# Input normalisation divided between VectorE and GpSimd, with startup loads reordered, one head epilogue moved later, and the final residual add moved to VectorE

A Trainium2 kernel in raw Bass, reviewed for correctness before it was run.

## The reference

~~~python
import jax, jax.numpy as jnp
from jax import lax
import numpy as np
D_MODEL = 1024
BATCH = 1
SEQ = 1024
DEPTH = 1
D_CONV = D_MODEL // 2
D_ATTN = D_MODEL - D_CONV
D_MIX = D_CONV + D_ATTN
HEAD_DIM = 64
N_HEADS = D_ATTN // HEAD_DIM
CONV_GROUPS = D_CONV // HEAD_DIM
CONV_WIDTH = 3
ROPE_DIM = HEAD_DIM // 4
ROPE_THETA = 500000.0
N_IDX_HEADS = 8
IDX_DIM = 64
TOPK_MAX = 256
Q_BLOCK = 128
EPS = 1e-6
kernel_name = "hybrid_conv_dsa_parallel_heads"
SPLIT_SIZES = [D_CONV, D_CONV, D_CONV, D_CONV,
               D_ATTN, D_ATTN, D_ATTN, D_ATTN,
               N_IDX_HEADS * IDX_DIM, IDX_DIM, N_IDX_HEADS]
D_IN = sum(SPLIT_SIZES)
def rmsnorm(x, gain):
    xf = x.astype(jnp.float32)
    inv = lax.rsqrt(jnp.mean(xf * xf, axis=-1, keepdims=True) + EPS)
    return (xf * inv).astype(x.dtype) * gain
def group_rmsnorm(y, gain, n_groups):
    shp = y.shape
    yg = y.reshape(shp[:-1] + (n_groups, shp[-1] // n_groups)).astype(jnp.float32)
    inv = lax.rsqrt(jnp.mean(yg * yg, axis=-1, keepdims=True) + EPS)
    return (yg * inv).reshape(shp).astype(y.dtype) * gain
def rope_partial(x, positions):
    half = ROPE_DIM // 2
    inv_freq = ROPE_THETA ** (-jnp.arange(half, dtype=jnp.float32) / half)
    ang = positions.astype(jnp.float32)[..., None] * inv_freq
    cos = jnp.cos(ang)[:, :, None, :]
    sin = jnp.sin(ang)[:, :, None, :]
    xr = x[..., :ROPE_DIM].astype(jnp.float32)
    x1, x2 = xr[..., :half], xr[..., half:]
    rot = jnp.concatenate([x1 * cos - x2 * sin, x1 * sin + x2 * cos], axis=-1).astype(x.dtype)
    return jnp.concatenate([rot, x[..., ROPE_DIM:]], axis=-1)
def short_conv_mixer(b_gate, c_gate, u, conv_w, conv_b):
    s = c_gate * u
    L = s.shape[1]
    sp = jnp.pad(s, ((0, 0), (CONV_WIDTH - 1, 0), (0, 0)))
    conv = conv_b + sum(conv_w[j] * sp[:, j:j + L, :] for j in range(CONV_WIDTH))
    return b_gate * conv
def dsa_sparse_attention(q, k, v, q_idx, k_idx, w_idx):
    Bsz, L = q.shape[0], q.shape[1]
    topk = min(TOPK_MAX, L // 4)
    n_blocks = L // Q_BLOCK
    idx_scale = IDX_DIM ** -0.5
    att_scale = HEAD_DIM ** -0.5
    key_pos = jnp.arange(L)
    gather = jax.vmap(lambda kb, ib: kb[ib])
    def block(i):
        t0 = i * Q_BLOCK
        q_b = lax.dynamic_slice_in_dim(q, t0, Q_BLOCK, axis=1)
        qi_b = lax.dynamic_slice_in_dim(q_idx, t0, Q_BLOCK, axis=1)
        wi_b = lax.dynamic_slice_in_dim(w_idx, t0, Q_BLOCK, axis=1)
        tq = t0 + jnp.arange(Q_BLOCK)
        dots = jnp.einsum('bqhd,bsd->bqhs', qi_b, k_idx) * idx_scale
        score = jnp.einsum('bqh,bqhs->bqs', wi_b.astype(jnp.float32),
                           jax.nn.relu(dots).astype(jnp.float32))
        causal = key_pos[None, :] <= tq[:, None]
        score = jnp.where(causal[None], score, -jnp.inf)
        _, sel = lax.top_k(score, topk)
        valid = sel <= tq[None, :, None]
        k_sel = gather(k, sel)
        v_sel = gather(v, sel)
        logits = jnp.einsum('bqhd,bqkhd->bqhk', q_b, k_sel).astype(jnp.float32) * att_scale
        logits = jnp.where(valid[:, :, None, :], logits, -jnp.inf)
        p = jax.nn.softmax(logits, axis=-1).astype(v.dtype)
        return jnp.einsum('bqhk,bqkhd->bqhd', p, v_sel)
    outs = lax.map(block, jnp.arange(n_blocks))
    return jnp.transpose(outs, (1, 0, 2, 3, 4)).reshape(Bsz, L, N_HEADS * HEAD_DIM)
def hybrid_layer(x, c, positions, w_ada, b_ada, norm_in, w_in, conv_w, conv_b,
                 gn_conv, gn_attn, w_out):
    Bsz, L, _ = x.shape
    mod = jax.nn.silu(c) @ w_ada + b_ada
    shift, scale, gate = jnp.split(mod, 3, axis=-1)
    h = rmsnorm(x, norm_in) * (1.0 + scale[:, None, :]) + shift[:, None, :]
    proj = h @ w_in
    cuts = [int(v) for v in np.cumsum(SPLIT_SIZES)[:-1]]
    (cb, cc, cu, cz, aq, ak, av, az, iq, ik, iw) = jnp.split(proj, cuts, axis=-1)
    y_conv = short_conv_mixer(cb, cc, cu, conv_w, conv_b)
    y_conv = group_rmsnorm(y_conv, gn_conv, CONV_GROUPS) * jax.nn.silu(cz)
    q = rope_partial(aq.reshape(Bsz, L, N_HEADS, HEAD_DIM), positions)
    k = rope_partial(ak.reshape(Bsz, L, N_HEADS, HEAD_DIM), positions)
    v = av.reshape(Bsz, L, N_HEADS, HEAD_DIM)
    q_idx = rope_partial(iq.reshape(Bsz, L, N_IDX_HEADS, IDX_DIM), positions)
    k_idx = rope_partial(ik[:, :, None, :], positions)[:, :, 0, :]
    w_idx = iw * (N_IDX_HEADS ** -0.5)
    y_attn = dsa_sparse_attention(q, k, v, q_idx, k_idx, w_idx)
    y_attn = group_rmsnorm(y_attn, gn_attn, N_HEADS) * jax.nn.silu(az)
    y = jnp.concatenate([y_conv, y_attn], axis=-1) @ w_out
    return x + gate[:, None, :] * y
def setup_inputs(seed: int = 0) -> dict:
    key = jax.random.key(seed)
    ks = jax.random.split(key, 14)
    f32 = jnp.float32
    x = jax.random.normal(ks[0], (BATCH, SEQ, D_MODEL), f32)
    c = jax.random.normal(ks[1], (BATCH, D_MODEL), f32)
    offsets = jax.random.randint(ks[2], (BATCH, 1), 0, 1024, dtype=jnp.int32)
    positions = (jnp.arange(SEQ, dtype=jnp.int32)[None, :] + offsets).astype(jnp.int32)
    w_ada = jax.random.normal(ks[3], (D_MODEL, 3 * D_MODEL), f32) * (0.5 * D_MODEL ** -0.5)
    b_ada = jax.random.normal(ks[4], (3 * D_MODEL,), f32) * 0.1
    norm_in = 1.0 + 0.05 * jax.random.normal(ks[5], (D_MODEL,), f32)
    w_in = jax.random.normal(ks[6], (D_MODEL, D_IN), f32) * (D_MODEL ** -0.5)
    conv_w = jax.random.normal(ks[7], (CONV_WIDTH, D_CONV), f32) * (CONV_WIDTH ** -0.5)
    conv_b = jax.random.normal(ks[8], (D_CONV,), f32) * 0.02
    gn_conv = 1.0 + 0.05 * jax.random.normal(ks[9], (D_CONV,), f32)
    gn_attn = 1.0 + 0.05 * jax.random.normal(ks[10], (D_ATTN,), f32)
    w_out = jax.random.normal(ks[11], (D_MIX, D_MODEL), f32) * (D_MIX ** -0.5)
    norm_f = 1.0 + 0.05 * jax.random.normal(ks[12], (D_MODEL,), f32)
    return {"x": x, "c": c, "positions": positions, "w_ada": w_ada, "b_ada": b_ada,
            "norm_in": norm_in, "w_in": w_in, "conv_w": conv_w, "conv_b": conv_b,
            "gn_conv": gn_conv, "gn_attn": gn_attn, "w_out": w_out, "norm_f": norm_f}
def reference(x, c, positions, w_ada, b_ada, norm_in, w_in, conv_w, conv_b,
              gn_conv, gn_attn, w_out, norm_f):
    h = x
    for _ in range(DEPTH):
        h = hybrid_layer(h, c, positions, w_ada, b_ada, norm_in, w_in, conv_w, conv_b,
                         gn_conv, gn_attn, w_out)
    return rmsnorm(h, norm_f)
_drawn_inputs = setup_inputs
def setup_inputs(seed=0):
    import zlib
    import numpy as np
    out = dict(_drawn_inputs(seed))
    spreads = {}
    factors = {'conv_b': 8.0, 'gn_conv': 7.071, 'gn_attn': 7.071}
    for name, (base, spread) in spreads.items():
        noise = np.random.default_rng([zlib.crc32(name.encode()), seed]).standard_normal(out[name].shape)
        drawn = base * np.exp(spread * noise) if base else spread * noise
        out[name] = __import__('jax').numpy.asarray(drawn.astype(out[name].dtype))
    for name, factor in factors.items():
        out[name] = (out[name] * factor).astype(out[name].dtype)
    return out
~~~

## The kernel before

This version passed the check below.

Parts that the change does not touch are left out, as marked.

~~~python
from contextlib import ExitStack
import numpy as np
import concourse.bass as bass
from concourse import mybir
P = 128
D = 1024
S = 1024
KT = D // P
NB = S // P
HD = 64
NH = 8
NIH = 8
NT = 4
ROPE = 16
TOPK = 256
ROUND = 8
HALF = 512
EPS = 1e-6
IDX_SCALE = float(HD) ** -0.5 * float(NIH) ** -0.5
ATT_SCALE = float(HD) ** -0.5
TAKEN = -3.0e38
FUTURE = -3.3e38
BIG = 1.0e30
MAGIC = 1.5 * 2.0 ** 23
PI = 3.1415925
# ... lines 26 to 29 left out
ALU = mybir.AluOpType
ACT = mybir.ActivationFunctionType
V_C, V_NORM, V_BSH, V_BSC = 0, 8, 16, 24
V_CW, V_CB, V_GC, V_GA = 32, 44, 48, 52
V_FREQ, V_SIGN, V_EPS, V_COLS = 56, 57, 58, 64
# ... lines 35 to 41 left out
UNITS = ([("ik", 0)] + [("aq", t) for t in range(NT)] + [("iq", t) for t in range(NT)]
         + [("ak", t) for t in range(NT)] + [("av", t) for t in range(NT)]
         + [(s, t) for t in range(NT) for s in ("cc", "cu", "cb", "cz")] + [("az", t) for t in range(NT)])
NU = len(UNITS)
UNIT = {u: n for n, u in enumerate(UNITS)}
STARTS = {s: 512 * i for i, s in enumerate(("cb", "cc", "cu", "cz", "aq", "ak", "av", "az", "iq"))}
NRAW = 2
# ... lines 49 to 55 left out
        ("cc", 0): [("vt", 2)],
        ("cu", 0): [("vt", 3)],
    }
    for t in range(NT):
        n = UNIT[("cz", t)] + 1
        after.setdefault(UNITS[n], []).append(("cn", t))
    out = []
    for n, u in enumerate(UNITS):
        out.append(("unit", n))
        out += after.get(u, [])
    return out
SCHEDULE = schedule()
EARLY = UNIT[("av", 0)]
SPLITS = {("unit", UNIT[("iq", 1)]): "aq", ("unit", UNIT[("ak", 1)]): "iq", ("unit", UNIT[("cc", 0)]): "ak"}
SCORES_IN = {UNIT[("ak", 3)]: (2, 8), UNIT[("av", 0)]: (4, 0), UNIT[("av", 1)]: (6, 0)}
HL_POOL = (2, 5)
IDX_BLOCKS = range(TOPK // P, NB)
NI = len(IDX_BLOCKS)
HALVINGS = 10
SUMS_AFTER = {2: 0, 4: 1, 6: 2, 7: 3}
NPROB = 3
Y_ORDER = [(0, 0), (1, 0), (0, 1), (1, 1)] + [(b, part) for b in range(2, NB) for part in range(2)]
Y_AT = {y: n for n, y in enumerate(Y_ORDER)}
PV_LAG = 2
OUT_TILES = {1: (3,), 2: (4,), 3: (5,), 4: (6,), 5: (7,), 6: (0, 1), 7: (2,)}
def build(nc, a):
    with ExitStack() as ctx:
        base = 16512
        used = [0]
        def at(name, shape, dt, kb):
            off = base + int(kb * 1024)
            assert off % 32 == 0
            return nc.alloc_sbuf_tensor_at(name, shape, dt, offset=off)
        def sem(name):
            return ctx.enter_context(nc.semaphore(name))
        arena = ctx.enter_context(nc.sbuf_tensor("arena", [P, 207 * 256], F32))
        hH = at("hH", [P, KT, S], F32R, 0)
        hL = at("hL", [P, KT, S], F32R, 32)
        wo = at("wo", [P, KT, D], F32, 32)
        raw = at("raw", [P, NRAW, KT, P], F32, 64)
        wH = at("wH", [P, 2, KT, P], F32R, 76)
        wL = at("wL", [P, 2, KT, P], F32R, 84)
# ... lines 98 to 133 left out
        T = {"iq": Tiq, "aq": Taqk, "ak": Taqk}
# ... lines 135 to 145 left out
        V = at("V", [P, NB, NT, 3 * HD], F32, 113)
# ... lines 147 to 170 left out
        bgate = at("bgate", [P, D], F32, 84)
        xe = at("xe", [P, 2, D], F32, 113)
        oe = at("oe", [P, 2, D], F32, 121)
        te = at("te", [P, 2, D], F32, 129)
        ps = ctx.enter_context(nc.psum_tensor("ps", [P, 8, HALF], F32))
        def two(b):
            return ps[:, b:b + 2, :].rearrange("p b n -> p (b n)")
        dx = nc.dram_tensor("rope_x", [3, NH, ROPE, S], F32).ap()
        dp = nc.dram_tensor("rope_partner", [3, NH, ROPE, S], F32).ap()
        dr = nc.dram_tensor("rope_rotated", [3, NH, ROPE, S], F32).ap()
        dqk = nc.dram_tensor("qk_halves", [2, 2, NT, P, S], F32).ap()
        s_const = sem("s_const"); s_pos = sem("s_pos")
        s_x = [sem(f"s_x{t}") for t in range(NB)]
        s_wa = [sem(f"s_wa{i}") for i in range(4)]
        s_ones = sem("s_ones"); s_csilu = sem("s_csilu"); s_sumsq = sem("s_sumsq")
        s_var = sem("s_var"); s_std = sem("s_std"); s_xn = sem("s_xn")
        s_xtp = sem("s_xtp"); s_xt = sem("s_xt")
        s_acc = sem("s_acc"); s_modp = sem("s_modp")
        s_h = sem("s_h"); s_hH = sem("s_hH"); s_hL = sem("s_hL"); s_hLp = sem("s_hLp")
        s_red = sem("s_red"); s_trig = sem("s_trig"); s_tab = sem("s_tab")
        s_raw = [sem(f"s_raw{i}") for i in range(NRAW)]
        s_wH = sem("s_wH"); s_wL = sem("s_wL")
        s_unit = sem("s_unit"); s_evac = sem("s_evac")
        s_iwt = sem("s_iwt"); s_iw = sem("s_iw")
        s_cx = sem("s_cx"); s_rot = sem("s_rot"); s_back = sem("s_back"); s_bounce = sem("s_bounce")
        s_kiH = sem("s_kiH"); s_kiL = sem("s_kiL"); s_kidup = sem("s_kidup")
        s_splH = sem("s_splH"); s_splL = sem("s_splL")
        s_spill = [sem("s_spill0"), sem("s_spill1")]
        s_idx = sem("s_idx"); s_relu = sem("s_relu"); s_score = sem("s_score")
        s_caus = sem("s_caus"); s_round = sem("s_round"); s_mask = sem("s_mask")
        s_range = sem("s_range"); s_halve = sem("s_halve"); s_count = sem("s_count"); s_need = sem("s_need")
# ... lines 202 to 214 left out
        s_gacc = sem("s_gacc"); s_gp = sem("s_gp"); s_gate = sem("s_gate"); s_nf = sem("s_nf"); s_bg = sem("s_bg")
        s_yH = sem("s_yH"); s_yL = sem("s_yL"); s_op = sem("s_op"); s_og = sem("s_og")
        s_xe = [sem("s_xe0"), sem("s_xe1")]
        s_res = sem("s_res"); s_fsq = sem("s_fsq"); s_fv = sem("s_fv"); s_fs = sem("s_fs")
        s_fin = sem("s_fin")
        s_out = [sem("s_out0"), sem("s_out1")]
        own_act = sem("own_act"); own_dve = sem("own_dve"); own_pool = sem("own_pool")
        SECT = {"aq": 0, "iq": 1, "ak": 2}
        NBOUNCE = 6
# ... lines 224 to 233 left out
        MAXIMA, SUMS = -1, -2
        ST = []
# ... lines 236 to 244 left out
        ST_AT = {u[:3]: n for n, u in enumerate(ST)}
        PV = [u for u in ST if u[1] >= 0]
        PV_AT = {u[:3]: n for n, u in enumerate(PV)}
# ... lines 248 to 257 left out
        @block.sync
        def _(sp):
            sp.dma_start(vec[:], a["vecs"]).then_inc(s_const, 16)
            sp.dma_start(identF[:], a["ident_f"]).then_inc(s_const, 16)
            sp.dma_start(pairs[:], a["pairs"]).then_inc(s_const, 16)
            sp.dma_start(identB[:], a["ident_b"]).then_inc(s_const, 16)
            def load(n):
                if NRAW <= n < NU + NRAW:
                    sp.wait_ge(s_wL, n - NRAW + 1)
                if n == 0:
                    sp.dma_start(raw[:, 0, :, 0:72], a["w_ik"]).then_inc(s_raw[0], 16)
                else:
                    sp.dma_start(raw[:, n % NRAW, :, :], a["w_units"][n - 1]).then_inc(s_raw[n % NRAW], 16)
            w_ada = a["w_ada"].rearrange("(k p) n -> k p n", p=P)
            for kt in range(KT):
                if kt == 3:
                    for t in range(NB):
                        sp.dma_start(xin[:, t, :], a["x"][0, P * t:P * t + P, :]).then_inc(s_x[t], 16)
                if kt >= 4:
                    sp.wait_ge(s_acc, kt - 3)
                sp.dma_start(wa[kt % 4][:], w_ada[kt, :, 0:2 * D]).then_inc(s_wa[kt % 4], 16)
                if kt in (3, 4):
                    load(kt - 3)
            for n in range(2, NRAW):
                load(n)
            sp.wait_ge(s_hL, KT - len(HL_POOL))
            sp.wait_ge(s_hLp, len(HL_POOL))
            sp.dma_start(posi[:], a["positions"][0:1, :].broadcast_to([P, S])).then_inc(s_pos, 16)
            def rope_out(sec):
                sp.wait_ge(s_evac, UNIT[(sec, NT - 1)] + 1)
                k = SECT[sec]
                for odd in range(2):
                    b = HD * odd
                    for (lo, n, dst, to) in ((0, 16, dx, 0), (0, 8, dp, 8), (8, 8, dp, 0)):
                        sp.dma_start(dst[k, odd::2, to:to + n, :].rearrange("t r s -> r t s"),
                                     T[sec][b + lo:b + lo + n, :, :]).then_inc(s_bounce, 16)
                sp.wait_ge(s_bounce, 16 * NBOUNCE * (k + 1) + 32 * k)
                sp.wait_ge(s_back, 16 if k == 0 else 16 + 32 * k)
                sp.dma_start(cx[:], dx[k].rearrange("h r s -> (h r) s")).then_inc(s_cx, 16)
                sp.dma_start(cs[:], dp[k].rearrange("h r s -> (h r) s")).then_inc(s_cx, 16)
# ... lines 298 to 305 left out
            def spill(sec):
                for t in range(NT):
                    m = NT * SECT[sec] + t
                    sp.wait_ge(s_splH, m + 1)
                    sp.wait_ge(s_splL, m + 1)
                    for half, src in enumerate((hlH[m % 2], hlL[m % 2])):
                        if sec == "iq":
                            for odd in range(2):
                                sp.dma_start(iqs[HD * half:HD * half + HD, 2 * t + odd, :].bitcast(F32),
                                             src[HD * odd:HD * odd + HD, :].bitcast(F32)).then_inc(s_spill[m % 2], 16)
                        else:
                            sp.dma_start(dqk[("aq", "ak").index(sec), half, t], src[:].bitcast(F32)).then_inc(s_spill[m % 2], 32)
            for kind, n in SCHEDULE:
                if kind != "unit":
                    continue
                if n + NRAW < NU:
                    load(n + NRAW)
                if UNITS[n] == ("aq", 0):
                    sp.wait_ge(s_evac, 1)
                    sp.wait_ge(s_tab, 1)
                    sp.dma_start(cx[0:16, :], Tik[0:16, :]).then_inc(s_cx, 16)
                    sp.dma_start(cs[0:8, :], Tik[8:16, :]).then_inc(s_cx, 16)
                    sp.dma_start(cs[8:16, :], Tik[0:8, :]).then_inc(s_cx, 16)
                    sp.wait_ge(s_rot, 1)
                    sp.dma_start(Tik[0:16, :], cx[0:16, :]).then_inc(s_back, 16)
                if UNITS[n] == ("aq", 2):
                    sp.wait_ge(s_kiH, 1)
                    sp.dma_start(iks1[HD:P, :].bitcast(F32), iks1[0:HD, :].bitcast(F32)).then_inc(s_kidup, 16)
                    sp.wait_ge(s_kiL, 1)
                    sp.dma_start(iks2[HD:P, :].bitcast(F32), iks2[0:HD, :].bitcast(F32)).then_inc(s_kidup, 16)
                sec, t = UNITS[n]
                if sec in SECT and t == NT - 1:
                    rope_out(sec)
                if UNITS[n] in (("iq", 0), ("ak", 0), ("av", 2)):
# ... lines 340 to 347 left out
            for h in range(NH):
                if h == 2:
                    sp.wait_ge(s_unit, NU)
                if h >= 3:
                    sp.wait_ge(s_st, PV_AT[(h - 3, 1, NB - 1)] + 1)
# ... lines 353 to 370 left out
            for b in range(2):
                sp.dma_start(xe[:, b, :], a["x"][0, P * b:P * b + P, :]).then_inc(s_xe[b], 16)
            for b in range(NB):
                sp.wait_ge(s_fin, b + 1)
                sp.dma_start(a["out"][0, P * b:P * b + P, :], oe[:, b % 2, :]).then_inc(s_out[b % 2], 16)
                if b + 2 < NB:
                    sp.wait_ge(s_res, b + 1)
                    sp.dma_start(xe[:, b % 2, :], a["x"][0, P * (b + 2):P * (b + 3), :]).then_inc(s_xe[b % 2], 16)
            for i in range(2):
                sp.wait_ge(s_out[i], 16 * (NB // 2))
        @block.tensor
        def _(pe):
            pe.wait_ge(s_const, 16 * 4)
            for kt in range(KT):
                if kt == 0:
                    pe.wait_ge(s_xn, NB)
                if kt >= 4:
                    pe.wait_ge(s_xt, kt - 3)
                for t in range(NB):
                    mm = pe.transpose(two(2 * (kt % 4))[:, P * t:P * t + P], xin[:, t, P * kt:P * kt + P], identF[:])
                mm.then_inc(s_xtp, 1)
            pe.wait_ge(s_acc, KT)
            pe.wait_ge(s_ones, 1)
            pe.wait_ge(s_xt, KT)
            for j in range(2 * KT):
                mm = pe.matmul(ps[:, 0, j:j + 1], acc[:, P * j:P * j + P], onesF[:], start=(j == 0), stop=True,
                               skip_group_check=True)
            mm.then_inc(s_modp, 1)
            def unit(n):
                m = 72 if n == 0 else P
                pe.wait_ge(s_wH, n + 1)
# ... lines 402 to 408 left out
                for half in range(2):
                    out = ps[0:m, 2 * (n % 2) + half, :]
                    cols = slice(HALF * half, HALF * half + HALF)
                    for kt in range(KT):
                        if n == 0 and half == 0:
                            pe.wait_ge(s_hH, kt + 1)
                            if kt in HL_POOL:
# ... lines 416 to 421 left out
                        at_step = KT * half + kt + 1
                        while b and at_step > first and scored * (2 * KT - first) < 2 * NIH * (at_step - first):
                            index_scores(b + scored // NIH, scored % NIH)
                            scored += 1
# ... lines 426 to 468 left out
            def logits(h, x):
# ... lines 470 to 474 left out
                if u == 0:
                    pe.wait_ge(s_evac, NU)
                if u >= 2:
                    pe.wait_ge(s_mx, u - 1)
# ... lines 479 to 582 left out
            for b in range(2, NB):
                pe.wait_ge(s_og, b - 1)
                out_part(b, 0)
                out_part(b, 1)
        @block.scalar
        def _(act):
            A = nc.scalar.activation
            act.wait_ge(s_const, 16 * 4)
            A(csilu, vec[:, V_C:V_C + KT], ACT.Silu).then_inc(s_csilu, 1)
            for t in range(NB):
                act.wait_ge(s_x[t], 16)
                if t >= 4:
                    act.wait_ge(s_sumsq, t - 3)
                A(two(2 * (t % 4)), xin[:, t, :], ACT.Square, accum_out=sumsq[:, t:t + 1]).then_inc(s_sumsq, 1)
            act.wait_ge(s_var, 1)
            A(rstd, sumsq, ACT.Sqrt).then_inc(s_std, 1)
            for kt in range(KT):
                act.wait_ge(s_xtp, kt + 1)
                A(xT[:, kt, :], two(2 * (kt % 4)), ACT.Copy).then_inc(s_xt, 1)
            def split_high(n):
                act.wait_ge(s_raw[n % NRAW], 16 * (n // NRAW + 1))
                if n >= 2:
                    act.wait_ge(s_unit, n - 1)
                m = 72 if n == 0 else P
                A(wH[:, n % 2, :, 0:m], raw[:, n % NRAW, :, 0:m], ACT.Copy).then_inc(s_wH, 1)
            split_high(0)
            split_high(1)
# ... lines 610 to 744 left out
            for b in range(NB):
                if b + 2 < NB:
                    high(b + 2, 0)
                    high(b + 2, 1)
                act.wait_ge(s_res, b + 1)
                if b >= 2:
                    act.wait_ge(s_out[b % 2], 16 * (b // 2))
                A(oe[:, b % 2, :], te[:, b % 2, :], ACT.Square, accum_out=fin[:, b:b + 1]).then_inc(s_fsq, 1)
                act.wait_ge(s_fv, b + 1)
                A(finr[:, b:b + 1], fin[:, b:b + 1], ACT.Sqrt).then_inc(s_fs, 1)
        @block.vector
        def _(dve):
            v = nc.vector
            chain = [0]
            def link(ins):
                chain[0] += 1
                ins.then_inc(own_dve, 1)
                dve.wait_ge(own_dve, chain[0])
            v.memset(onesF[:], 1.0).then_inc(s_ones, 1)
            for r in range(ROUND):
                v.memset(ramp[:, r:r + 1], float(r)).then_inc(s_ones, 1)
            dve.wait_ge(s_csilu, 1)
            def ada_sum(kt):
                dve.wait_ge(s_wa[kt % 4], 16 * (kt // 4 + 1))
                if kt == 0:
                    v.tensor_scalar(acc[:], wa[0][:], csilu[:, 0:1], None, ALU.mult).then_inc(s_acc, 1)
                else:
                    dve.wait_ge(s_acc, kt)
                    v.scalar_tensor_tensor(acc[:], wa[kt % 4][:], csilu[:, kt:kt + 1], acc[:], ALU.mult, ALU.add).then_inc(s_acc, 1)
            for kt in range(3):
                ada_sum(kt)
            dve.wait_ge(s_sumsq, NB)
            v.tensor_scalar(sumsq, sumsq, 1.0 / D, EPS, ALU.mult, ALU.add).then_inc(s_var, 1)
            dve.wait_ge(s_std, 1)
            link(v.reciprocal(rstd, rstd))
            for t in range(NB):
                v.tensor_scalar(xin[:, t, :], xin[:, t, :], rstd[:, t:t + 1], None, ALU.mult).then_inc(s_xn, 1)
            for kt in range(3, KT):
                ada_sum(kt)
            dve.wait_ge(s_modp, 1)
            v.tensor_tensor(shift, ps[:, 0, 0:KT], vec[:, V_BSH:V_BSH + KT], ALU.add)
            link(v.tensor_tensor(amp, ps[:, 0, KT:2 * KT], vec[:, V_BSC:V_BSC + KT], ALU.add))
            link(v.scalar_tensor_tensor(amp, amp, 1.0, vec[:, V_NORM:V_NORM + KT], ALU.add, ALU.mult))
            for kt in range(KT + 1):
                if kt < KT:
                    dve.wait_ge(s_xt, kt + 1)
                    v.tensor_scalar(xT[:, kt, :], xT[:, kt, :], amp[:, kt:kt + 1], shift[:, kt:kt + 1], ALU.mult, ALU.add).then_inc(s_h, 1)
                if kt >= 1 and kt - 1 not in HL_POOL:
                    low_h(v, dve, kt - 1, s_hL)
            dve.wait_ge(s_pos, 16)
            link(v.tensor_copy(ang[:], posi[:]))
            link(v.tensor_scalar(ang[:], ang[:], vec[:, V_FREQ:V_FREQ + 1], None, ALU.mult))
            link(v.tensor_scalar(turns[:], ang[:], 1.0 / (2 * np.pi), MAGIC, ALU.mult, ALU.add))
            link(v.tensor_scalar(turns[:], turns[:], MAGIC, None, ALU.subtract))
            for part in two_pi_parts():
                link(v.scalar_tensor_tensor(ang[:], turns[:], -part, ang[:], ALU.mult, ALU.add))
            v.tensor_scalar(ang[:], ang[:], PI, -PI, ALU.min, ALU.max).then_inc(s_red, 1)
            dve.wait_ge(own_act, 1)
            v.tensor_scalar(turns[:], turns[:], -1.0, float(np.pi / 2), ALU.mult, ALU.add).then_inc(s_red, 1)
            dve.wait_ge(s_trig, 2)
            v.tensor_scalar(tabS[:], tabS[:], vec[:, V_SIGN:V_SIGN + 1], None, ALU.mult).then_inc(s_tab, 1)
            dve.wait_ge(s_tab, 1)
            def rotate(k, n, count):
                dve.wait_ge(s_cx, count)
                v.tensor_tensor(cx[0:n, :], cx[0:n, :], tabC[0:n, :], ALU.mult)
                link(v.tensor_tensor(cs[0:n, :], cs[0:n, :], tabS[0:n, :], ALU.mult))
                v.tensor_tensor(cx[0:n, :], cx[0:n, :], cs[0:n, :], ALU.add).then_inc(s_rot, 1)
            rotate(0, ROPE, 48)
            dve.wait_ge(s_iwt, 1)
# ... lines 814 to 816 left out
            link(v.tensor_scalar(wg, iwp, 0.0, 2.0, ALU.is_ge, ALU.mult))
            link(v.tensor_scalar(wg, wg, 1.0, None, ALU.subtract))
            v.scalar_tensor_tensor(wf, iwp, IDX_SCALE, wg, ALU.mult, ALU.mult).then_inc(s_iw, 1)
            dve.wait_ge(s_kiH, 1)
# ... lines 821 to 830 left out
            for i in IDX_BLOCKS:
                n = (i + 1) * P
                for h in range(NIH):
                    u = NIH * (i - 2) + h
                    dve.wait_ge(s_relu, u + 1)
                    if h == 0:
                        v.tensor_scalar(score_of(i), relu[:, u % 2, 0:n], wsgn[:, i, 0:1], None, ALU.mult).then_inc(s_score, 1)
                    else:
                        dve.wait_ge(s_score, u)
                        v.scalar_tensor_tensor(score_of(i), relu[:, u % 2, 0:n], wsgn[:, i, h:h + 1], score_of(i),
                                               ALU.mult, ALU.add).then_inc(s_score, 1)
                b = i - IDX_BLOCKS[0]
                dve.wait_ge(s_score, NIH * (b + 1))
                v.tensor_reduce(lo[:, b:b + 1], score_of(i), mybir.AxisListType.X, ALU.min).then_inc(s_range, 1)
                v.tensor_reduce(step[:, b:b + 1], score_of(i), mybir.AxisListType.X, ALU.max).then_inc(s_range, 1)
            def find_threshold():
# ... lines 847 to 851 left out
                with dve.Fori(0, HALVINGS):
                    v.tensor_tensor(cand, lo, step, ALU.add).then_inc(s_halve, 1)
                    dve.wait_ge(s_halve, 1)
                    for b, i in enumerate(IDX_BLOCKS):
# ... lines 856 to 859 left out
                    dve.wait_ge(s_halve, NI + 1)
                    v.tensor_scalar(good, count, float(TOPK), None, ALU.is_ge).then_inc(s_halve, 1)
                    dve.wait_ge(s_halve, NI + 2)
                    v.tensor_tensor(count, good, step, ALU.mult).then_inc(s_halve, 1)
                    v.scalar_tensor_tensor(good, good, -TAKEN, cand, ALU.mult, ALU.add).then_inc(s_halve, 1)
                    dve.wait_ge(s_halve, NI + 4)
                    v.tensor_tensor(lo, lo, count, ALU.add).then_inc(s_halve, 1)
                    v.tensor_tensor(hi, hi, good, ALU.min).then_inc(s_halve, 1)
                    v.tensor_scalar(step, step, 0.5, None, ALU.mult).then_inc(s_halve, 1)
                    dve.wait_ge(s_halve, NI + 7)
                    dve.sem_clear(s_halve)
            def take_above():
                for b, i in enumerate(IDX_BLOCKS):
# ... lines 873 to 877 left out
                    dve.wait_ge(s_count, 2 * b + 1)
                    v.scalar_tensor_tensor(score_of(i), above[:, 0:n], TAKEN, score_of(i), ALU.mult, ALU.add).then_inc(s_count, 1)
                dve.wait_ge(s_count, 2 * NI)
                v.tensor_scalar(need, count, -1.0, float(TOPK), ALU.mult, ALU.add).then_inc(s_need, 1)
                dve.wait_ge(s_most, 1)
                link(v.tensor_scalar(most, most, 1.0 / ROUND, 0.5 - 0.5 / ROUND, ALU.mult, ALU.add))
# ... lines 884 to 886 left out
            def top_keys(i):
# ... lines 888 to 890 left out
                with dve.Fori(0, dve.value_load(rounds[0:1, b:b + 1], min_val=1, max_val=TOPK // ROUND)):
# ... lines 892 to 894 left out
                    v.tensor_scalar(limit, limit, 1.0, -TAKEN, ALU.subtract, ALU.mult).then_inc(s_round, 1)
                    v.tensor_scalar(mine, mine, float(ROUND), None, ALU.subtract).then_inc(s_round, 1)
                    dve.wait_ge(s_round, 4)
                    v.tensor_tensor(m8[:], m8[:], limit, ALU.min).then_inc(s_round, 1)
# ... lines 899 to 911 left out
            def row_max(h, x):
# ... lines 913 to 918 left out
                src = two(2 * (u % 2))[:, 0:(i + 1) * P]
                v.tensor_tensor_reduce(src, src, bias_of(i), 1.0, -3.0e38, ALU.add, ALU.max, mx[:, i:i + 1]).then_inc(s_mx, 1)
            def max_parts(h):
                dve.wait_ge(s_mx, NB * (h + 1))
                if h >= 1:
                    dve.wait_ge(s_mt, h)
                link(v.tensor_scalar(mparts[:, 0:NB], mx[:], -1.0, None, ALU.mult))
                v.scalar_tensor_tensor(mparts[:, NB:2 * NB], mx[:], -1.0, mparts[:, 0:NB], ALU.mult, ALU.subtract).then_inc(s_mp, 1)
            def max_rows(h):
# ... lines 928 to 942 left out
            def gate_sum(kt):
                dve.wait_ge(s_gw[kt % 2], 16 * (kt // 2 + 1))
                if kt == 0:
                    v.tensor_scalar(gate[:], gw[:, 0, :], csilu[:, 0:1], None, ALU.mult).then_inc(s_gacc, 1)
                else:
                    dve.wait_ge(s_gacc, kt)
                    v.scalar_tensor_tensor(gate[:], gw[:, kt % 2, :], csilu[:, kt:kt + 1], gate[:], ALU.mult, ALU.add).then_inc(s_gacc, 1)
            def pair_gate(t):
                dve.wait_ge(s_yn, t + 1)
                v.scalar_tensor_tensor(ya[:, t, :], ya[:, t, :], vec[:, V_GA + t:V_GA + t + 1], azs[:, t, :],
                                       ALU.mult, ALU.mult).then_inc(s_ya, 1)
            def low_y(b, part):
                dve.wait_ge(s_yH, Y_AT[(b, part)] + 1)
                k = slice(NT * part, NT * part + NT)
                v.tensor_tensor(yL[b % 2][:, k, :], (yconv, ya)[part][:, :, P * b:P * b + P],
                                yH[b % 2][:, k, :].bitcast(F32), ALU.subtract).then_inc(s_yL, 1)
            for x in range(NB):
                row_max(0, x)
            max_parts(0)
            max_rows(0)
            for h in range(NH):
                more = h + 1 < NH
                for x in range(NB - 1):
                    if x == 2 and h:
                        head_out(h - 1, 1)
                    if more:
                        row_max(h + 1, x)
                head_out(h, 0)
                if more:
                    row_max(h + 1, NB - 1)
                    max_parts(h + 1)
                    max_rows(h + 1)
                if 2 <= h <= 5:
                    gate_sum(2 * h - 4)
                    gate_sum(2 * h - 3)
                if h in (3, 5, 7):
                    pair_gate(h // 2 - 1)
            low_y(0, 0)
            low_y(1, 0)
            dve.wait_ge(s_gp, 1)
            dve.wait_ge(s_bg, 16)
            v.tensor_tensor(gate[:], two(2), bgate[:], ALU.add).then_inc(s_gate, 1)
            head_out(NH - 1, 1)
            pair_gate(NT - 1)
            low_y(0, 1)
            low_y(1, 1)
            dve.wait_ge(s_gate, 1)
            dve.wait_ge(s_nf, 16)
            for b in range(NB):
                dve.wait_ge(s_op, b + 1)
                if b >= 2:
                    dve.wait_ge(s_fin, b - 1)
                v.tensor_tensor(te[:, b % 2, :], two(2 * (b % 2)), gate[:], ALU.mult).then_inc(s_og, 1)
                if b + 2 < NB:
                    low_y(b + 2, 0)
                    low_y(b + 2, 1)
                dve.wait_ge(s_fsq, b + 1)
                v.tensor_scalar(fin[:, b:b + 1], fin[:, b:b + 1], 1.0 / D, EPS, ALU.mult, ALU.add).then_inc(s_fv, 1)
                dve.wait_ge(s_fs, b + 1)
                link(v.reciprocal(finr[:, b:b + 1], finr[:, b:b + 1]))
                if b >= 2:
                    dve.wait_ge(s_out[b % 2], 16 * (b // 2))
                v.scalar_tensor_tensor(oe[:, b % 2, :], te[:, b % 2, :], finr[:, b:b + 1], normf[:], ALU.mult, ALU.mult).then_inc(s_fin, 1)
        @block.gpsimd
        def _(pool):
            g = nc.gpsimd
            g.memset(onesB[:], 1.0).then_inc(s_vones, 1)
            def split_low(n):
                m = 72 if n == 0 else P
                pool.wait_ge(s_wH, n + 1)
                g.tensor_tensor(wL[:, n % 2, :, 0:m], raw[:, n % NRAW, :, 0:m], wH[:, n % 2, :, 0:m].bitcast(F32),
                                ALU.subtract).then_inc(s_wL, 1)
            split_low(0)
            split_low(1)
            for kt in HL_POOL:
                low_h(g, pool, kt, s_hLp)
            for kind, n in SCHEDULE:
                if kind == "unit":
                    sec, t = UNITS[n]
                    if sec != "cb" and n + 2 < NU and n != EARLY:
                        split_low(n + 2)
                    if sec == "cb":
                        pool.wait_ge(s_evac, UNIT[("cu", t)] + 1)
                        if t == 0:
                            pool.wait_ge(s_splL, 3 * NT)
                            g.memset(convs[:, 0:2], 0.0).then_inc(s_pad, 1)
                        g.tensor_tensor(convs[:, 2:2 + S], convc[:], convu[:], ALU.mult).then_inc(s_cvs, 1)
                        split_low(n + 2)
                        pool.wait_ge(s_cvt, 3 * t + 2)
                        g.tensor_tensor(conv0[:], conv0[:], conv1[:], ALU.add).then_inc(s_cvy, 1)
                        pool.wait_ge(s_cvt, 3 * t + 3)
                        pool.wait_ge(s_cvy, 2 * t + 1)
                        g.tensor_tensor(conv0[:], conv0[:], conv1[:], ALU.add).then_inc(own_pool, 1)
                        pool.wait_ge(own_pool, 3 * t + 1)
                        pool.wait_ge(s_evac, n + 1)
                        g.tensor_tensor(convb[:], convb[:], conv0[:], ALU.mult).then_inc(s_cvy, 1)
                elif kind == "idx":
                    pool.wait_ge(s_score, NIH * (n - 1))
                    pool.wait_ge(s_range, 2 * (n - 1))
                    d = score_of(n)[:, P * n:P * n + P]
                    g.affine_select(out=d, in_=d, compare_op=ALU.is_ge, fill=FUTURE, base=0, pattern=[[-1, P]],
# ... lines 1044 to 1046 left out
                elif kind == "cn":
                    pool.wait_ge(s_cvr, n + 1)
                    pool.wait_ge(s_cvy, 2 * n + 2)
                    g.tensor_tensor(convb[:], convb[:], conv1[:], ALU.mult).then_inc(own_pool, 1)
                    pool.wait_ge(own_pool, 3 * n + 2)
                    g.tensor_scalar(convb[:], convb[:], vec[:, V_GC + n:V_GC + n + 1], None, ALU.mult).then_inc(own_pool, 1)
                    pool.wait_ge(own_pool, 3 * n + 3)
                    pool.wait_ge(s_evac, UNIT[("cz", n)] + 1)
                    g.tensor_tensor(yconv[:, n, :], yconv[:, n, :], convb[:], ALU.mult).then_inc(s_cvn, 1)
                if (kind, n) == ("unit", 5):
                    g.memset(bias[:, 0:3 * P], 0.0).then_inc(s_vones, 1)
                    pool.wait_ge(s_vones, 2)
                    for i in range(2):
                        d = bias_of(i)[:, P * i:P * i + P]
                        g.affine_select(out=d, in_=d, compare_op=ALU.is_ge, fill=-BIG, base=0, pattern=[[-1, P]],
                                        channel_multiplier=1).then_inc(s_vones, 1)
                if (kind, n) == ("unit", UNIT[("cb", 1)]):
                    pool.wait_ge(s_need, 1)
                    g.partition_all_reduce(most, need, P, bass.bass_isa.ReduceOp.max).then_inc(s_most, 1)
                if (kind, n) == ("unit", UNIT[("av", 0)]):
                    pool.wait_ge(s_idx, NIH * len(IDX_BLOCKS))
                    g.memset(V[:, :, :, HD:2 * HD], 1.0).then_inc(s_vones, 1)
                if SPLITS.get((kind, n)) == "ak":
                    for t in range(NT):
                        section_low(g, pool, SPLITS[(kind, n)], t)
            def pair_square(t):
                pool.wait_ge(s_o, 4 * (t + 1))
                if t == 0:
                    g.memset(onesq[:], 1.0).then_inc(s_onesq, 1)
                else:
                    pool.wait_ge(s_yn, t)
                g.tensor_tensor(ysq[:], ya[:, t, :], ya[:, t, :], ALU.mult).then_inc(s_ysq, 1)
            def pair_scale(t):
                pool.wait_ge(s_yrs, 2 * t + 2)
                g.tensor_tensor(ya[:, t, :], ya[:, t, :], ysq[:], ALU.mult).then_inc(s_yn, 1)
            def out_low(h):
                for ct in OUT_TILES[h]:
                    done = sum(len(OUT_TILES[x]) for x in range(1, h)) + OUT_TILES[h].index(ct)
                    pool.wait_ge(s_woH, done + 1)
                    g.tensor_tensor(hL[:, ct, :], wo[:, ct, :], hH[:, ct, :].bitcast(F32),
                                    ALU.subtract).then_inc(s_woL, 1)
            out_low(1)
            for t in range(NT):
                pair_square(t)
                if t < NT - 1:
                    out_low(2 * t + 2)
                pair_scale(t)
                if t < NT - 1:
                    out_low(2 * t + 3)
            for b in range(NB):
                pool.wait_ge(s_og, b + 1)
                pool.wait_ge(s_xe[b % 2], 16 * (b // 2 + 1))
                g.tensor_tensor(te[:, b % 2, :], te[:, b % 2, :], xe[:, b % 2, :], ALU.add).then_inc(s_res, 1)
INPUTS = ("x", "positions", "w_ada", "w_out", "norm_f", "b_gate", "w_ik", "w_units", "vecs", "ident_f", "ident_b",
          "pairs", "delta")
def kernel(x, c, positions, w_ada, b_ada, norm_in, w_in, conv_w, conv_b, gn_conv, gn_attn, w_out, norm_f):
    import ml_dtypes
    import concourse.bacc as bacc
    from concourse.bass_utils import run_bass_kernel_spmd
    def columns(v):
        return np.asarray(v).reshape(-1, P).T
    w_in = np.asarray(w_in)
    tiles = np.stack([w_in[:, STARTS[s] + P * t:STARTS[s] + P * t + P] for s, t in UNITS[1:]])
    freq = np.float32(500000.0) ** (-np.arange(ROPE // 2, dtype=np.float32) / np.float32(ROPE // 2))
    row = np.arange(P) % ROPE
    vecs = np.zeros((P, V_COLS), np.float32)
    for at, v in ((V_C, c), (V_NORM, norm_in), (V_BSH, b_ada[:D]), (V_BSC, b_ada[D:2 * D]), (V_CW, conv_w),
                  (V_CB, conv_b), (V_GC, gn_conv), (V_GA, gn_attn)):
# ... lines 1115 to 1120 left out
    arrays = {
        "x": x, "positions": positions, "w_ada": w_ada, "w_out": w_out, "norm_f": norm_f, "b_gate": b_ada[2 * D:],
        "w_ik": w_in[:, 4608:4680].reshape(KT, P, 72).transpose(1, 0, 2),
        "w_units": tiles.reshape(NU - 1, KT, P, P).transpose(0, 2, 1, 3),
        "vecs": vecs, "ident_f": np.eye(P, dtype=np.float32), "ident_b": np.eye(P).astype(ml_dtypes.bfloat16),
        "pairs": (group[:, None] == group[None, :]).astype(np.float32),
        "delta": (np.arange(16)[:, None, None] % NB == np.arange(NB)[None, :, None]).repeat(P, 2).astype(ml_dtypes.bfloat16),
    }
    arrays = {"in_" + k: np.ascontiguousarray(arrays[k]) for k in INPUTS}
    nc = bacc.Bacc("TRN2", target_bir_lowering=False, num_devices=1)
    aps = {k: nc.dram_tensor("in_" + k, arrays["in_" + k].shape, mybir.dt.from_np(arrays["in_" + k].dtype),
                             kind="ExternalInput").ap() for k in INPUTS}
    aps["out"] = nc.dram_tensor("out", (1, S, D), F32, kind="ExternalOutput").ap()
# ... lines 1134 to 1136 left out
~~~

## The change

The change shortens the start and the tail of the kernel. VectorE now scales only the first five row tiles of `xin` by `rstd`. GpSimd scales the other three once `s_rstd` signals, and the transposes wait for both shares. The first four `w_ada` slices and their partial sums go ahead of the `x` loads, and the third raw weight unit is fetched before the positions. In the attention loop `head_out(h - 1, 1)` runs two row maxima later, and in the output loop VectorE adds the residual itself, which removes a hop through GpSimd.

~~~diff
--- before.py
+++ after.py
@@ -67,8 +67,9 @@
 SCHEDULE = schedule()
 EARLY = UNIT[("av", 0)]
 SPLITS = {("unit", UNIT[("iq", 1)]): "aq", ("unit", UNIT[("ak", 1)]): "iq", ("unit", UNIT[("cc", 0)]): "ak"}
 SCORES_IN = {UNIT[("ak", 3)]: (2, 8), UNIT[("av", 0)]: (4, 0), UNIT[("av", 1)]: (6, 0)}
+XN_DVE = 5
 HL_POOL = (2, 5)
 IDX_BLOCKS = range(TOPK // P, NB)
 NI = len(IDX_BLOCKS)
 HALVINGS = 10
@@ -182,9 +183,9 @@
         s_const = sem("s_const"); s_pos = sem("s_pos")
         s_x = [sem(f"s_x{t}") for t in range(NB)]
         s_wa = [sem(f"s_wa{i}") for i in range(4)]
         s_ones = sem("s_ones"); s_csilu = sem("s_csilu"); s_sumsq = sem("s_sumsq")
-        s_var = sem("s_var"); s_std = sem("s_std"); s_xn = sem("s_xn")
+        s_var = sem("s_var"); s_std = sem("s_std"); s_xn = sem("s_xn"); s_rstd = sem("s_rstd"); s_xnp = sem("s_xnp")
         s_xtp = sem("s_xtp"); s_xt = sem("s_xt")
         s_acc = sem("s_acc"); s_modp = sem("s_modp")
         s_h = sem("s_h"); s_hH = sem("s_hH"); s_hL = sem("s_hL"); s_hLp = sem("s_hLp")
         s_red = sem("s_red"); s_trig = sem("s_trig"); s_tab = sem("s_tab")
@@ -269,18 +270,17 @@
                 else:
                     sp.dma_start(raw[:, n % NRAW, :, :], a["w_units"][n - 1]).then_inc(s_raw[n % NRAW], 16)
             w_ada = a["w_ada"].rearrange("(k p) n -> k p n", p=P)
             for kt in range(KT):
-                if kt == 3:
+                if kt == 4:
                     for t in range(NB):
                         sp.dma_start(xin[:, t, :], a["x"][0, P * t:P * t + P, :]).then_inc(s_x[t], 16)
                 if kt >= 4:
                     sp.wait_ge(s_acc, kt - 3)
                 sp.dma_start(wa[kt % 4][:], w_ada[kt, :, 0:2 * D]).then_inc(s_wa[kt % 4], 16)
-                if kt in (3, 4):
-                    load(kt - 3)
-            for n in range(2, NRAW):
-                load(n)
+                if kt in (4, 5):
+                    load(kt - 4)
+            load(NRAW)
             sp.wait_ge(s_hL, KT - len(HL_POOL))
             sp.wait_ge(s_hLp, len(HL_POOL))
             sp.dma_start(posi[:], a["positions"][0:1, :].broadcast_to([P, S])).then_inc(s_pos, 16)
             def rope_out(sec):
@@ -317,9 +317,9 @@
                             sp.dma_start(dqk[("aq", "ak").index(sec), half, t], src[:].bitcast(F32)).then_inc(s_spill[m % 2], 32)
             for kind, n in SCHEDULE:
                 if kind != "unit":
                     continue
-                if n + NRAW < NU:
+                if 1 <= n < NU - NRAW:
                     load(n + NRAW)
                 if UNITS[n] == ("aq", 0):
                     sp.wait_ge(s_evac, 1)
                     sp.wait_ge(s_tab, 1)
@@ -382,9 +382,10 @@
         def _(pe):
             pe.wait_ge(s_const, 16 * 4)
             for kt in range(KT):
                 if kt == 0:
-                    pe.wait_ge(s_xn, NB)
+                    pe.wait_ge(s_xn, XN_DVE)
+                    pe.wait_ge(s_xnp, NB - XN_DVE)
                 if kt >= 4:
                     pe.wait_ge(s_xt, kt - 3)
                 for t in range(NB):
                     mm = pe.transpose(two(2 * (kt % 4))[:, P * t:P * t + P], xin[:, t, P * kt:P * kt + P], identF[:])
@@ -770,17 +771,18 @@
                     v.tensor_scalar(acc[:], wa[0][:], csilu[:, 0:1], None, ALU.mult).then_inc(s_acc, 1)
                 else:
                     dve.wait_ge(s_acc, kt)
                     v.scalar_tensor_tensor(acc[:], wa[kt % 4][:], csilu[:, kt:kt + 1], acc[:], ALU.mult, ALU.add).then_inc(s_acc, 1)
-            for kt in range(3):
+            for kt in range(4):
                 ada_sum(kt)
             dve.wait_ge(s_sumsq, NB)
             v.tensor_scalar(sumsq, sumsq, 1.0 / D, EPS, ALU.mult, ALU.add).then_inc(s_var, 1)
             dve.wait_ge(s_std, 1)
             link(v.reciprocal(rstd, rstd))
-            for t in range(NB):
+            v.tensor_copy(rstd, rstd).then_inc(s_rstd, 1)
+            for t in range(XN_DVE):
                 v.tensor_scalar(xin[:, t, :], xin[:, t, :], rstd[:, t:t + 1], None, ALU.mult).then_inc(s_xn, 1)
-            for kt in range(3, KT):
+            for kt in range(4, KT):
                 ada_sum(kt)
             dve.wait_ge(s_modp, 1)
             v.tensor_tensor(shift, ps[:, 0, 0:KT], vec[:, V_BSH:V_BSH + KT], ALU.add)
             link(v.tensor_tensor(amp, ps[:, 0, KT:2 * KT], vec[:, V_BSC:V_BSC + KT], ALU.add))
@@ -962,9 +964,9 @@
             max_rows(0)
             for h in range(NH):
                 more = h + 1 < NH
                 for x in range(NB - 1):
-                    if x == 2 and h:
+                    if x == 4 and h:
                         head_out(h - 1, 1)
                     if more:
                         row_max(h + 1, x)
                 head_out(h, 0)
@@ -992,8 +994,11 @@
                 dve.wait_ge(s_op, b + 1)
                 if b >= 2:
                     dve.wait_ge(s_fin, b - 1)
                 v.tensor_tensor(te[:, b % 2, :], two(2 * (b % 2)), gate[:], ALU.mult).then_inc(s_og, 1)
+                dve.wait_ge(s_og, b + 1)
+                dve.wait_ge(s_xe[b % 2], 16 * (b // 2 + 1))
+                v.tensor_tensor(te[:, b % 2, :], te[:, b % 2, :], xe[:, b % 2, :], ALU.add).then_inc(s_res, 1)
                 if b + 2 < NB:
                     low_y(b + 2, 0)
                     low_y(b + 2, 1)
                 dve.wait_ge(s_fsq, b + 1)
@@ -1006,8 +1011,11 @@
         @block.gpsimd
         def _(pool):
             g = nc.gpsimd
             g.memset(onesB[:], 1.0).then_inc(s_vones, 1)
+            pool.wait_ge(s_rstd, 1)
+            for t in range(XN_DVE, NB):
+                g.tensor_scalar(xin[:, t, :], xin[:, t, :], rstd[:, t:t + 1], None, ALU.mult).then_inc(s_xnp, 1)
             def split_low(n):
                 m = 72 if n == 0 else P
                 pool.wait_ge(s_wH, n + 1)
                 g.tensor_tensor(wL[:, n % 2, :, 0:m], raw[:, n % NRAW, :, 0:m], wH[:, n % 2, :, 0:m].bitcast(F32),
@@ -1092,12 +1100,8 @@
                     out_low(2 * t + 2)
                 pair_scale(t)
                 if t < NT - 1:
                     out_low(2 * t + 3)
-            for b in range(NB):
-                pool.wait_ge(s_og, b + 1)
-                pool.wait_ge(s_xe[b % 2], 16 * (b // 2 + 1))
-                g.tensor_tensor(te[:, b % 2, :], te[:, b % 2, :], xe[:, b % 2, :], ALU.add).then_inc(s_res, 1)
 INPUTS = ("x", "positions", "w_ada", "w_out", "norm_f", "b_gate", "w_ik", "w_units", "vecs", "ident_f", "ident_b",
           "pairs", "delta")
 def kernel(x, c, positions, w_ada, b_ada, norm_in, w_in, conv_w, conv_b, gn_conv, gn_attn, w_out, norm_f):
     import ml_dtypes
~~~

## The check

The check is the build for the chip, then a run in the instruction-level simulator with its race detector on. The run must end, and the outputs must be finite and agree with the reference within bounds. The ways it can end:

A. it passes
B. a data race: two accesses to the same memory (SBUF, PSUM or DRAM) that nothing orders, a PSUM bank conflict among them
C. a semaphore race: a wait that different increments can meet, or an increment or clear that is not ordered with a wait and can change what the wait sees
D. deadlock or hang: instructions wait on each other for ever, whether the build finds the cycle, the simulator stops, or the run times out
E. NaN or inf turns up in an output or on the way
F. wrong values: finite, but they differ from the reference by more than the check allows
G. a read of memory that was never written or still holds another tile's data, or an access out of bounds
H. the build refuses the kernel: no space, an operand or instruction that the hardware rules do not allow, or a check of the builder such as low-precision accumulation
I. the chip stops the program with an error

## The review, before the run

**`rstd` (least trust).** ACT writes the square root and DVE waits on `s_std`. Then `link(v.reciprocal(rstd, rstd))` increments `own_dve` and waits for it.

The new line `v.tensor_copy(rstd, rstd).then_inc(s_rstd, 1)` writes all eight columns again. GpSimd is ordered behind it by `pool.wait_ge(s_rstd, 1)`. VectorE is not: the next instruction is the t = 0 `v.tensor_scalar(xin[:, t, :], xin[:, t, :], rstd[:, t:t + 1], ...)`. It reads `rstd[:, 0:1]` with no `dve.wait_ge(s_rstd, 1)` in between. The `link` wait covers the reciprocal, not the copy.

Program order is not enough here. The Trainium skill's VectorE page says that the drain between two VectorE instructions does not make a read-after-write safe, and that a [P,1] scalar operand can be read stale. The kernel follows that rule elsewhere:
- `ada_sum` waits on its own `s_acc`.
- `gate` waits on its own `s_gate`.
- ACT waits on its own `s_sumsq` before reusing a PSUM pair.
- The new residual add has `dve.wait_ge(s_og, b + 1)`.

The copy stores the values already there, so numbers would probably agree. A race detector judges accesses, not values. None of the five VectorE reads is ordered after the copy by a wait.

**`xin` split.** VectorE takes t = 0..4, giving `s_xn` = 5. GpSimd takes 5..7, giving `s_xnp` = 3. PE waits for 5 and `NB - XN_DVE` = 3. GpSimd's accesses follow the loads and ACT's squares through `s_x`, `s_sumsq`, DVE and `s_rstd`. Safe.

**Startup order.** SP issues `wa` 0..3 and all `x` loads before its first `s_acc` wait. `ada_sum(0..3)` raises `s_acc` to 4, and SP needs 1..4 for kt = 4..7. `load(0)` and `load(1)` follow at kt = 4 and 5. GpSimd blocking on `s_rstd` before `split_low(0)` closes no cycle, because `s_rstd` needs nothing from GpSimd.

**`load(NRAW)`.** This is `load(2)`. It waits for `s_wL` >= 1, so both readers of raw slot 0 have finished. `s_wL` needs `load(0)`, the transposes and ACT's `split_high(0)`, and nothing that SP issues later. The loop's `1 <= n < NU - NRAW` skips exactly the unit already loaded, so every `s_raw` count stays the same.

**`head_out(h - 1, 1)` at x == 4.** Two more row maxima now come before the PSUM release. This is safe only if PE issues logits x = 2 and 3 of the next head before it needs that release. That PE code is left out, so some deadlock risk stays open.

**Output loop.** The `te` product and the add are ordered by `s_og` >= b + 1. `xe` is ordered by `s_xe[b % 2]` >= 16 * (b // 2 + 1). SP reloads `xe` only after `s_res`. ACT squares `te` after `s_res`, and DVE's final read of `te` follows `s_fsq`. Reuse of `te` waits for `s_fin` >= b - 1. `s_res` still gets eight increments, now all from DVE, and the GpSimd loop is gone. Safe.

**Legality and numerics.** A GpSimd `tensor_scalar` with a per-partition pointer already exists in the conv branch. `te` and `xe` start at the same partition. The arithmetic is unchanged.

Chances: A 16%, B 74%, C 2%, D 5%, E 0.5%, F 1%, G 0.5%, H 0.5%, I 0.5%.

Forecast: B

## The result

The version failed with a data race.

~~~text
RaceCondition: Single-core race (core 0)
READ(small_64) without proper synchronization with prior op WRITE(small_64) which is DVE instruction #16, but this READ is only synchronized with DVE instructions through #15.
Prior Instruction I-5273 : DVE TensorCopy wait:S[own_dve]>=1 out=[dt.float32@small_64_set+16:[[64, 128], [1, 8]]] in=[dt.float32@small_64_set+16:[[64, 128], [1, 8]]]  update:S[s_rstd]++1
Current Instruction I-5274 : DVE TensorScalarPtr out=[dt.float32@xin_72_set:[[8192, 128], [1, 1024]]] in=[dt.float32@xin_72_set:[[8192, 128], [1, 1024]], dt.float32@small_64_set+16:[[64, 128], [1, 1]]] op0=AluOpType.mult reverse0=False op1=AluOpType.bypass reverse1=False apply_transpose=False is_tensor_scalar_addr=False is_scalar_tensor_tensor=False is_tensor_tensor_scan=False negate_second_output=False  update:S[s_xn]++1
~~~

## The repair

A later version passed the same check. Against the failing version:

~~~diff
--- before.py
+++ after.py
@@ -62,19 +62,18 @@
     out = []
     for n, u in enumerate(UNITS):
         out.append(("unit", n))
         out += after.get(u, [])
     return out
 SCHEDULE = schedule()
 EARLY = UNIT[("av", 0)]
 SPLITS = {("unit", UNIT[("iq", 1)]): "aq", ("unit", UNIT[("ak", 1)]): "iq", ("unit", UNIT[("cc", 0)]): "ak"}
 SCORES_IN = {UNIT[("ak", 3)]: (2, 8), UNIT[("av", 0)]: (4, 0), UNIT[("av", 1)]: (6, 0)}
-XN_DVE = 5
 HL_POOL = (2, 5)
 IDX_BLOCKS = range(TOPK // P, NB)
 NI = len(IDX_BLOCKS)
 HALVINGS = 10
 SUMS_AFTER = {2: 0, 4: 1, 6: 2, 7: 3}
 NPROB = 3
 Y_ORDER = [(0, 0), (1, 0), (0, 1), (1, 1)] + [(b, part) for b in range(2, NB) for part in range(2)]
 Y_AT = {y: n for n, y in enumerate(Y_ORDER)}
 PV_LAG = 2
@@ -178,19 +177,19 @@
             return ps[:, b:b + 2, :].rearrange("p b n -> p (b n)")
         dx = nc.dram_tensor("rope_x", [3, NH, ROPE, S], F32).ap()
         dp = nc.dram_tensor("rope_partner", [3, NH, ROPE, S], F32).ap()
         dr = nc.dram_tensor("rope_rotated", [3, NH, ROPE, S], F32).ap()
         dqk = nc.dram_tensor("qk_halves", [2, 2, NT, P, S], F32).ap()
         s_const = sem("s_const"); s_pos = sem("s_pos")
         s_x = [sem(f"s_x{t}") for t in range(NB)]
         s_wa = [sem(f"s_wa{i}") for i in range(4)]
         s_ones = sem("s_ones"); s_csilu = sem("s_csilu"); s_sumsq = sem("s_sumsq")
-        s_var = sem("s_var"); s_std = sem("s_std"); s_xn = sem("s_xn"); s_rstd = sem("s_rstd"); s_xnp = sem("s_xnp")
+        s_var = sem("s_var"); s_std = sem("s_std"); s_xn = sem("s_xn")
         s_xtp = sem("s_xtp"); s_xt = sem("s_xt")
         s_acc = sem("s_acc"); s_modp = sem("s_modp")
         s_h = sem("s_h"); s_hH = sem("s_hH"); s_hL = sem("s_hL"); s_hLp = sem("s_hLp")
         s_red = sem("s_red"); s_trig = sem("s_trig"); s_tab = sem("s_tab")
         s_raw = [sem(f"s_raw{i}") for i in range(NRAW)]
         s_wH = sem("s_wH"); s_wL = sem("s_wL")
         s_unit = sem("s_unit"); s_evac = sem("s_evac")
         s_iwt = sem("s_iwt"); s_iw = sem("s_iw")
         s_cx = sem("s_cx"); s_rot = sem("s_rot"); s_back = sem("s_back"); s_bounce = sem("s_bounce")
@@ -377,20 +376,19 @@
                     sp.wait_ge(s_res, b + 1)
                     sp.dma_start(xe[:, b % 2, :], a["x"][0, P * (b + 2):P * (b + 3), :]).then_inc(s_xe[b % 2], 16)
             for i in range(2):
                 sp.wait_ge(s_out[i], 16 * (NB // 2))
         @block.tensor
         def _(pe):
             pe.wait_ge(s_const, 16 * 4)
             for kt in range(KT):
                 if kt == 0:
-                    pe.wait_ge(s_xn, XN_DVE)
-                    pe.wait_ge(s_xnp, NB - XN_DVE)
+                    pe.wait_ge(s_xn, NB)
                 if kt >= 4:
                     pe.wait_ge(s_xt, kt - 3)
                 for t in range(NB):
                     mm = pe.transpose(two(2 * (kt % 4))[:, P * t:P * t + P], xin[:, t, P * kt:P * kt + P], identF[:])
                 mm.then_inc(s_xtp, 1)
             pe.wait_ge(s_acc, KT)
             pe.wait_ge(s_ones, 1)
             pe.wait_ge(s_xt, KT)
             for j in range(2 * KT):
@@ -772,20 +770,19 @@
                 else:
                     dve.wait_ge(s_acc, kt)
                     v.scalar_tensor_tensor(acc[:], wa[kt % 4][:], csilu[:, kt:kt + 1], acc[:], ALU.mult, ALU.add).then_inc(s_acc, 1)
             for kt in range(4):
                 ada_sum(kt)
             dve.wait_ge(s_sumsq, NB)
             v.tensor_scalar(sumsq, sumsq, 1.0 / D, EPS, ALU.mult, ALU.add).then_inc(s_var, 1)
             dve.wait_ge(s_std, 1)
             link(v.reciprocal(rstd, rstd))
-            v.tensor_copy(rstd, rstd).then_inc(s_rstd, 1)
-            for t in range(XN_DVE):
+            for t in range(NB):
                 v.tensor_scalar(xin[:, t, :], xin[:, t, :], rstd[:, t:t + 1], None, ALU.mult).then_inc(s_xn, 1)
             for kt in range(4, KT):
                 ada_sum(kt)
             dve.wait_ge(s_modp, 1)
             v.tensor_tensor(shift, ps[:, 0, 0:KT], vec[:, V_BSH:V_BSH + KT], ALU.add)
             link(v.tensor_tensor(amp, ps[:, 0, KT:2 * KT], vec[:, V_BSC:V_BSC + KT], ALU.add))
             link(v.scalar_tensor_tensor(amp, amp, 1.0, vec[:, V_NORM:V_NORM + KT], ALU.add, ALU.mult))
             for kt in range(KT + 1):
                 if kt < KT:
@@ -1006,21 +1003,18 @@
                 dve.wait_ge(s_fs, b + 1)
                 link(v.reciprocal(finr[:, b:b + 1], finr[:, b:b + 1]))
                 if b >= 2:
                     dve.wait_ge(s_out[b % 2], 16 * (b // 2))
                 v.scalar_tensor_tensor(oe[:, b % 2, :], te[:, b % 2, :], finr[:, b:b + 1], normf[:], ALU.mult, ALU.mult).then_inc(s_fin, 1)
         @block.gpsimd
         def _(pool):
             g = nc.gpsimd
             g.memset(onesB[:], 1.0).then_inc(s_vones, 1)
-            pool.wait_ge(s_rstd, 1)
-            for t in range(XN_DVE, NB):
-                g.tensor_scalar(xin[:, t, :], xin[:, t, :], rstd[:, t:t + 1], None, ALU.mult).then_inc(s_xnp, 1)
             def split_low(n):
                 m = 72 if n == 0 else P
                 pool.wait_ge(s_wH, n + 1)
                 g.tensor_tensor(wL[:, n % 2, :, 0:m], raw[:, n % NRAW, :, 0:m], wH[:, n % 2, :, 0:m].bitcast(F32),
                                 ALU.subtract).then_inc(s_wL, 1)
             split_low(0)
             split_low(1)
             for kt in HL_POOL:
                 low_h(g, pool, kt, s_hLp)
~~~

## Which parts matter

Each of these was run through the same check:

- only the part of the repair at lines 386 to 387 (from `pe.wait_ge(s_xn, XN_DVE)`) of the failing version: failed with a data race, as before
- only the part of the repair at lines 781 to 782 (from `v.tensor_copy(rstd, rstd).then_inc(s_rstd, 1)`) of the failing version: deadlocked ("DeadlockException: Deadlock detected! / simulate(): machine quiescent with 60 timeline(s) still parked — deadlock: /   core 0 I-165: parked on SemWait { wait: SyncWait { sync_type: semaphore, id: 136, ant_name: Some("s_wL"), wait_mode: sem_ge_imm, wait_value: Some(1), wait_reg: None }, receive_overhead_ns: 0 }")
- only the part of the repair at lines 1015 to 1017 (from `pool.wait_ge(s_rstd, 1)`) of the failing version: failed with a data race, as before
- the repair without its part at lines 71 to 71 (from `XN_DVE = 5`) of the failing version: passed the check
- the repair without its part at lines 187 to 187 (from `s_var = sem("s_var"); s_std = sem("s_std"); s_xn = sem("s_xn"); s_rstd`) of the failing version: passed the check

## Why

**The fault.** In the vector block these lines follow each other:

`link(v.reciprocal(rstd, rstd))`
`v.tensor_copy(rstd, rstd).then_inc(s_rstd, 1)`
`v.tensor_scalar(xin[:, t, :], xin[:, t, :], rstd[:, t:t + 1], None, ALU.mult).then_inc(s_xn, 1)`

`link` raises `own_dve` on the reciprocal and makes VectorE wait for it. The copy then writes all eight columns of `rstd` again and raises `s_rstd`. VectorE never waits on `s_rstd`; only GpSimd does, with `pool.wait_ge(s_rstd, 1)`.

**How the message arises.** Counting VectorE's compute instructions in code order:
- one memset of `onesF` and eight of `ramp` are #1 to #9;
- `ada_sum(0)` to `ada_sum(3)` are #10 to #13;
- the `sumsq` scale is #14, the reciprocal #15 and the copy #16.

The wait printed on the copy, `S[own_dve]>=1`, is the one that `link` placed. It orders what follows after #15, hence "only synchronized with DVE instructions through #15".

The current instruction reads one column at `small_64_set+16`, where the copy's eight columns start. It writes `xin_72_set` from its beginning. Both fit the t = 0 trip. The t = 1 to 4 trips read columns the same copy wrote, also without a wait; the report shows only the first.

**What the repair does.** It deletes the copy, so #16 no longer writes `rstd`. VectorE's readers are then ordered behind the last writer by the wait after the reciprocal. That is a cure for the race, paid for by giving up the split: VectorE scales all eight tiles again.

The runs of parts separate its pieces:
- The PE part alone and the GpSimd part alone each still failed with a data race, as before. Both leave the copy and the unordered read in place.
- The VectorE part alone ended the race but deadlocked. With the copy gone, nothing increments `s_rstd`. In GpSimd's code `pool.wait_ge(s_rstd, 1)` stands before `split_low(0)`, the first instruction to raise `s_wL`. The wait shown, `s_wL` at 1, has the value of SP's `sp.wait_ge(s_wL, n - NRAW + 1)` in `load(NRAW)` with n = 2. So SP is held by GpSimd, which is held by a signal that no longer exists. PE's `pe.wait_ge(s_xnp, NB - XN_DVE)` could not be met either.
- The repair without removing `XN_DVE = 5`, or without removing the two semaphore declarations, passed. Those removals are tidying.

So deleting the copy removes the race. The GpSimd removal goes with it because its wait lost its producer. PE must drop its wait on `s_xnp`, since the GpSimd removal leaves that semaphore no producer, and wait for `s_xn` at `NB`, since VectorE again scales all eight tiles. The VectorE loop over `NB` takes back the three tiles.

**Unrelated.** The repair keeps the reordered loads, `load(NRAW)`, `head_out` at `x == 4` and the residual add on VectorE, and it passed.

**Not settled.** A smaller repair would keep the split and put `dve.wait_ge(s_rstd, 1)` after the copy; not run. No run shows whether the split is otherwise sound. Combinations of only two of the three functional parts were also not run.

## On a chip

Probably no wrong numbers would follow here: the copy stores back the values it read, and the wait after the reciprocal has already made those visible, so a stale read gives the same bits. The ordering itself is really missing, since the Trainium skill's page "VectorE: DVE Perf Modes" records that a [P,1] result of `tensor_reduce` used as the next instruction's scalar operand was read stale without a semaphore. The first part rests on the code and that page; no chip run is shown.

## The review in hindsight

The review was right in letter and cause. The deciding step was to ask, of the new write to `rstd`, which later wait covers it: "The `link` wait covers the reciprocal, not the copy." It named the t = 0 read of `rstd[:, 0:1]`, which the tool reported, and it saw that equal values do not satisfy a detector that judges accesses.

It left a share for deadlock because of `head_out(h - 1, 1)` at `x == 4`, where the PE code is not printed. The repair keeps that line and passed, so that suspicion is closed. Its argument that blocking GpSimd on `s_rstd` closes no cycle was not tested by any run, since the failing version stopped earlier and the repair removes that wait. No real flaw is visible.

## What to carry to other kernels

When an instruction is added to carry a signal to another engine, treat whatever it writes as a new write and look for a wait or an explicit drain that covers it ahead of every later reader, including readers on the same engine. A wait on the instruction before it does not cover it, and writing the same values back does not satisfy the race detector. When a signalling instruction is taken out, look up every wait on its semaphore: each needs another producer that gives the same ordering, or has to go, together with the work it guards unless another wait orders that work. Here, applying only the part that deletes the copy turned the race into a deadlock.
